# A change to a kernel

A Trainium2 kernel in Tile. Each change is traced through the code before it is run; then its result is given, and at the end why.

## The inputs

From the reference program:

~~~python
D_MODEL = 1024
BATCH = 1
SEQ = 512
DEPTH = 1
CHUNK = 64
GMLP_GROUPS = 8
GMLP_GROUP_DIM = 64
GMLP_WIDTH = GMLP_GROUPS * GMLP_GROUP_DIM
GMLP_BLOCK = 128
DIFF_HEADS = 8
DIFF_QK_DIM = 64
DIFF_V_DIM = 2 * DIFF_QK_DIM
DIFF_QK_WIDTH = DIFF_HEADS * 2 * DIFF_QK_DIM
DIFF_WIDTH = DIFF_HEADS * DIFF_V_DIM
Q_BLOCK = 128
N_GROUPS = 4
EXPERTS_PER_GROUP = 8
N_EXPERTS = N_GROUPS * EXPERTS_PER_GROUP
EXPERT_TOPK = 2
EXPERT_HIDDEN = 512
DISPATCH_BLOCK = 256
ALPHA = (2.0 * DEPTH) ** 0.25
BETA = (8.0 * DEPTH) ** -0.25
LN_EPS = 1e-5
RMS_EPS = 1e-5
OFF_U = 0
OFF_V = OFF_U + GMLP_WIDTH
OFF_Q = OFF_V + GMLP_WIDTH
OFF_K = OFF_Q + DIFF_QK_WIDTH
OFF_VAL = OFF_K + DIFF_QK_WIDTH
OFF_GA = OFF_VAL + DIFF_WIDTH
OFF_GB = OFF_GA + D_MODEL
IN_WIDTH = OFF_GB + D_MODEL
kernel_name = 'hybrid_gmlp_diffattn_hmoe_deepnorm'
~~~

The reference program's inputs, by name, type and shape:

~~~text
x: float32 [1, 512, 1024]
w_in: float32 [1, 1024, 6144]
b_in: float32 [1, 6144]
sg_ln_g: float32 [1, 512]
sg_ln_b: float32 [1, 512]
sg_w: float32 [1, 8, 128, 128]
sg_b: float32 [1, 8, 128]
w_branch_a: float32 [1, 512, 1024]
lam_q1: float32 [1, 64]
lam_k1: float32 [1, 64]
lam_q2: float32 [1, 64]
lam_k2: float32 [1, 64]
subln_g: float32 [1, 128]
w_branch_b: float32 [1, 1024, 1024]
w_out: float32 [1, 1024, 1024]
ln1_g: float32 [1, 1024]
ln1_b: float32 [1, 1024]
w_group: float32 [1, 1024, 4]
b_group: float32 [1, 4]
w_expert: float32 [1, 1024, 32]
b_expert: float32 [1, 32]
w_gate: float32 [1, 32, 1024, 512]
w_up: float32 [1, 32, 1024, 512]
w_down: float32 [1, 32, 512, 1024]
ln2_g: float32 [1, 1024]
ln2_b: float32 [1, 1024]
~~~

## The kernel

This version passes the check below. Parts that the changes do not touch are left out, as marked.

~~~python
import math
from contextlib import ExitStack
import concourse.bass as bass
import concourse.tile as tile
from concourse import mybir
from concourse.bass import ds
from concourse._compat import with_exitstack
# ... lines 8 to 13 stand in the diff
OP = mybir.AluOpType
AX = mybir.AxisListType.X
PS = bass.MemoryType.PSUM
T = 512
D = 1024
NT = 4
HEADS = 8
E = 32
FF = 512
CAP = 64
ALPHA = 2.0 ** 0.25
LAM_INIT = 0.8 - 0.6 * math.exp(-0.3 * 0)
# ... lines 26 to 31 stand in the diff
@with_exitstack
def hybrid_block(ctx: ExitStack, tc: tile.TileContext, x, w_in, b_in, sg_ln_g, sg_ln_b, sg_w, sg_b,
                 w_branch_a, lam_q1, lam_k1, lam_q2, lam_k2, subln_g, w_branch_b, w_out,
                 ln1_g, ln1_b, w_group, b_group, w_expert, b_expert, w_gate, w_up, w_down,
                 ln2_g, ln2_b, out, dbg=None):
    nc = tc.nc
    dbg = dbg or {}
    V, S, G, P = nc.vector, nc.scalar, nc.gpsimd, nc.tensor
    psum = ctx.enter_context(tc.tile_pool(name="psum", bufs=1, space=PS))
    def bank(tag):
        return psum.tile([128, 512], F32, name="ps_" + tag, tag=tag, bufs=4)
# ... lines 43 to 45 left out
    const = ctx.enter_context(tc.tile_pool(name="const", bufs=1, side="left"))
    ident = const.tile([128, 128], F32, name="ident")
    G.memset(ident, 0.0)
    G.affine_select(out=ident, in_=ident, pattern=[[-1, 128]], compare_op=OP.not_equal, fill=1.0,
                    base=0, channel_multiplier=1)
    eps_c = const.tile([128, 1], F32, name="eps_c")
    G.memset(eps_c, EPS)
    def bcast(pool, src, off, n, name, **kw):
        t = pool.tile([128, n], F32, name=name, **kw)
        G.dma_start(t, dram(src, off, [[0, 128], [1, n]]))
        return t
    RS = const.tile([128, NT, E], F32, name="RS")
    LA = const.tile([128, NT, 40], F32, name="LA")
    M8 = const.tile([128, NT, 2, 8], F32, name="M8")
    O1 = const.tile([128, NT, E], F32, name="O1")
    G.memset(LA, -BIG)
    Wm = const.tile([128, NT, E], F32, name="Wm")
    def mkpool(stack, name, side):
        return stack.enter_context(tc.tile_pool(name=name, bufs=1, side=side, reuse_waits="tile"))
    big = mkpool(ctx, "big", "right")
    def slot(tag, dtype=F32, shape=(128, 4, 512)):
# ... lines 67 to 74 stand in the diff
    g1 = ExitStack()
    gp1 = mkpool(g1, "gp1", "left")
    def split(src, hi, lo):
        S.copy(hi, src)
        V.tensor_sub(lo, src, hi.bitcast(F32))
    wcount = [0]
    def wunit(parts, nsplit=3):
        return wsplit(wload(parts), nsplit)
    def wload(parts):
        raw = big.tile([128, 2, 512], F32, name="wraw", tag="raw", bufs=2)
        c = 0
        for src, row0, ld, col0, n in parts:
            nc.sync.dma_start(raw[:, :, c:c + n], dram(src, row0 * ld + col0, [[ld, 128], [128 * ld, 2], [1, n]]))
            c += n
        return raw
    def wsplit(raw, nsplit=3):
        w = slot(f"W{wcount[0] % nsplit}", F32R, [128, 2] + list(raw.shape[1:]))
        wcount[0] += 1
        split(raw, w[:, 0], w[:, 1])
        return w[:, 0], w[:, 1]
    def mm3(o, lh, ll, rh, rl, first, last):
        P.matmul(o, lhsT=lh, rhs=rh, start=first, stop=False)
        P.matmul(o, lhsT=lh, rhs=rl, start=False, stop=False)
        P.matmul(o, lhsT=ll, rhs=rh, start=False, stop=last)
    for i in range(2):
        big.tile([128, 2, 512], F32, name="wraw", tag="raw", bufs=2)
    W_ = [slot(f"W{i}", F32R) for i in range(3)]
    X = [slot(f"X{i}", F32R) for i in range(4)]
    O = [slot(f"O{i}") for i in range(4)]
    xT = [(X[d // 2][:, 2 * (d % 2)], X[d // 2][:, 2 * (d % 2) + 1]) for d in range(8)]
    oT = []
    def load_x(d):
        t = O[d // 4][:, d % 4].rearrange("p (t c) -> p t c", t=NT)
        nc.sync.dma_start(t, dram(x, d * 128, [[D, 128], [128 * D, NT], [1, 128]]))
        return t
    def transpose_x(d, xs):
        pt = bank("w")
        for t in range(NT):
            P.transpose(pt[:, t * 128:(t + 1) * 128], xs[:, t], ident)
        split(pt, *xT[d])
# ... lines 115 to 122 left out
    qp = mkpool(att, "qp", "left")
    ap = mkpool(att, "ap", "left")
    dist = qp.tile([128, 512], F32, name="dist")
    G.iota(dist, pattern=[[-1, 512]], base=384, channel_multiplier=1, allow_small_or_imprecise_dtypes=True)
    S.activation(dist, dist, AF.Abs)
    G.memset(dist[0:64, 448:512], BIG)
    aT = [(ap.tile([128, n], F32R, name=f"aTh{g}"), ap.tile([128, n], F32R, name=f"aTl{g}"))
          for g, n in ((0, 512), (1, 384), (2, 512))]
    for i in range(2):
        G.memset(aT[2][i][:, 0:128].bitcast(F32), 0.0)
    brow = gp1.tile([49, 128], F32, name="brow")
    G.dma_start(brow[0:48, :], dram(b_in, 0, [[128, 48], [1, 128]]))
    G.dma_start(brow[48:49, :], subln_g)
    bcol = const.tile([128, 49], F32, name="bcol")
    sub8 = const.tile([128, 1], F32, name="sub8")
    def bias_columns():
        pb = bank("w")
        P.transpose(pb[:, :49], brow, ident[:49, :49])
        V.tensor_copy(bcol, pb[:, :49])
        V.tensor_scalar(sub8, bcol[:, 48:49], 1.0 - LAM_INIT, None, op0=OP.mult)
    lam = const.tile([128, 1], F32, name="lam")
    lbuf = ap.tile([128, 512], F32, name="lbuf", tag="e30")
    lq = lbuf[:, 0:256].rearrange("p (i c) -> p i c", i=4)
    for i, src in enumerate((lam_q1, lam_k1, lam_q2, lam_k2)):
        G.dma_start(lq[:, i, :], dram(src, 0, [[0, 128], [1, 64]]))
    def lambda_value():
        lscr, lsum, lexp = lbuf[:, 256:320], lbuf[:, 320:322], lbuf[:, 322:324]
        for i in range(2):
            V.scalar_tensor_tensor(lscr, lq[:, 2 * i], 1.0, lq[:, 2 * i + 1], op0=OP.mult, op1=OP.mult,
                                   accum_out=lsum[:, i:i + 1])
        S.activation(lexp, lsum, AF.Exp)
        V.tensor_scalar(lam, lexp[:, 0:1], lexp[:, 1:2], LAM_INIT, op0=OP.subtract, op1=OP.add)
    def project_qkv(u):
        heads = []
        acc = [bank("acc") for _ in range(4)]
        def prepare(k2):
# ... lines 159 to 162 left out
            raw = wload(parts)
            for i in range(2):
                transpose_x(2 * k2 + i, xs[i])
            return wsplit(raw)
        def project(k2, hi, lo):
            for c in range(4):
                for kk in range(2):
                    k = 2 * k2 + kk
                    cs = slice(c * 128, (c + 1) * 128)
                    mm3(acc[c], hi[:, kk, cs], lo[:, kk, cs], xT[k][0], xT[k][1], k == 0, k == 7)
        with ExitStack() as order:
            if u == 0:
                order.enter_context(tc.manual_schedule())
# ... lines 176 to 182 left out
        for j in range(2):
# ... lines 184 to 190 left out
            for ps, bi, hi, lo in ((acc[j], 8 + h, qh, ql), (acc[2 + j], 16 + h, kh, kl)):
                b = bcol[:, bi:bi + 1]
                S.activation(hi, ps, AF.Identity, bias=b)
                V.scalar_tensor_tensor(lo, ps, b, hi.bitcast(F32), op0=OP.add, op1=OP.subtract)
# ... lines 195 to 205 left out
        raw = [bank("acc" if u else "w") for _ in range(2)]
        for k4 in range(2):
            rw = big.tile([128, 4, 256], F32, name="wraw", tag="raw", bufs=2)
            nc.sync.dma_start(rw, dram(w_in, k4 * 512 * 6144 + OFF_VAL + u * 256, [[6144, 128], [128 * 6144, 4], [1, 256]]))
            hi, lo = wsplit(rw)
            for t in range(NT):
                ts = slice(t * 128, (t + 1) * 128)
                o = raw[t // 2][:, (t % 2) * 256:(t % 2) * 256 + 256]
                for kk in range(4):
# ... lines 215 to 225 left out
    def attend(h, QS, K1, kl, vh, vl):
# ... lines 227 to 231 left out
        at = []
# ... lines 233 to 254 left out
        tiles = []
        for g, n in ((0, 512), (1, 384), (2, 384)):
            pt = bank("w")
# ... lines 258 to 276 left out
        S.copy(o32, po)
        return o32
    def mean_squares(o32):
        pm = bank("w")
        for r in range(2):
            sq = [ap.tile([128, T], F32, name="sq", tag=tag) for tag in ("e30", "e31", "bias", "sq")]
            for c in range(4):
                S.activation(sq[c], o32[4 * r + c], AF.Square)
            for c in range(4):
                P.matmul(pm[32 * c:32 * c + 32, :], lhsT=strip[:, r], rhs=sq[c], start=r == 0, stop=r == 1,
                         skip_group_check=True)
        return pm
    def sublayer_norm(o32, pm):
# ... lines 290 to 294 left out
        G.iota(hw[:, 0].rearrange("p (r c) n -> p r c n", r=2), pattern=[[1, 2], [32, 4], [0, 128]], base=0,
               channel_multiplier=-1, allow_small_or_imprecise_dtypes=True)
        V.tensor_scalar(hw[:, 1], hw[:, 0], -16.0, None, op0=OP.is_equal)
        V.scalar_tensor_tensor(hsel, hw[:, 0], 0.0, hw[:, 1], op0=OP.is_equal, op1=OP.add)
# ... lines 299 to 303 left out
        S.activation(rinv[:, 0], pm, AF.Sqrt, bias=eps_c)
        V.reciprocal(rinv[:, 0], rinv[:, 0])
        S.copy(rms, rinv[:, 0])
        S.activation(rinv[:, 1], rms.bitcast(F32), AF.Copy, scale=low[:, 0:1])
        V.scalar_tensor_tensor(rms, rinv[:, 0], low[:, 1:2], rinv[:, 1], op0=OP.mult, op1=OP.add)
        on = []
        for h in range(HEADS):
            pb = bank("w")
            P.matmul(pb, lhsT=hsel[:, h], rhs=rms, start=True, stop=True)
            on.append(gp.tile([128, T], F32, name="on", bufs=2))
            V.scalar_tensor_tensor(on[h], o32[h], sub8, pb, op0=OP.mult, op1=OP.mult)
            if h % 2:
                O[h // 2] = slot(f"O{h // 2}", F32R)
# ... lines 317 to 326 left out
    for part, dst in ((1, vv), (0, uu)):
        if part == 0:
            pm = mean_squares(o32)
        acc = [bank("acc") for _ in range(NT)]
        buv = bcast(gp1, b_in, part * 512, 512, "buv")
        for k2 in range(4):
            hi, lo = wunit([(w_in, k2 * 256, 6144, part * 512, 512)])
            for t in range(NT):
                ts = slice(t * 128, (t + 1) * 128)
                for kk in range(2):
                    k = 2 * k2 + kk
                    mm3(acc[t], xT[k][0][:, ts], xT[k][1][:, ts], hi[:, kk], lo[:, kk], k == 0, k == 7)
        for t in range(NT):
            V.tensor_tensor(dst[:, t], acc[t], buv, op=OP.add)
            S.activation(dst[:, t], dst[:, t], AF.Gelu)
    att.close()
    late = mkpool(ctx, "late", "right")
    Z = [slot(f"Z{i}", F32R) for i in range(2)]
    zT = [(Z[f // 2][:, 2 * (f % 2)], Z[f // 2][:, 2 * (f % 2) + 1]) for f in range(4)]
    slot("E0")
    gm = ExitStack()
    gp = mkpool(gm, "gp", "left")
# ... lines 349 to 353 left out
    sgg = bcast(gp, sg_ln_g, 0, 512, "sgg")
    sgb = bcast(gp, sg_ln_b, 0, 512, "sgb")
    bsr = gp.tile([8, 128], F32, name="bsr")
    G.dma_start(bsr, sg_b[0])
    pb = bank("w")
    P.transpose(pb[:, :8], bsr, ident[:8, :8])
# ... lines 360 to 365 left out
    for g in range(2):
        pt = bank("w")
        for i in range(4):
            P.transpose(pt[:, i * 128:(i + 1) * 128], wsr[:, 4 * g + i, :], ident)
        th = gp.tile([128, 4, 128], F32R, name=f"wsh{g}")
        tl = gp.tile([128, 4, 128], F32R, name=f"wsl{g}")
        split(pt.rearrange("p (a b) -> p a b", a=4), th, tl)
# ... lines 373 to 375 left out
    def norm_stats(pool, src, nchunk, name):
        st = pool.tile([128, nchunk, 6], F32, name=name + "st", bufs=2)
        for i in range(nchunk):
            V.bn_stats(st[:, i], src[:, i * 512:(i + 1) * 512])
        return norm_finish(pool, st, name)
    def norm_finish(pool, st, name):
        mv = pool.tile([128, 2], F32, name=name + "mv", bufs=2)
        V.bn_aggr(mv, st)
        rstd = pool.tile([128, 1], F32, name=name + "rstd", bufs=2)
        S.activation(rstd, mv[:, 1:2], AF.Sqrt, bias=eps_c)
        V.reciprocal(rstd, rstd)
        return mv[:, 0:1], rstd
    for t in range(NT):
        mean, rstd = norm_stats(gp, vv[:, t], 1, "sg")
        V.scalar_tensor_tensor(vv[:, t], vv[:, t], mean, sgg, op0=OP.subtract, op1=OP.mult)
        V.scalar_tensor_tensor(vv[:, t], vv[:, t], rstd, sgb, op0=OP.mult, op1=OP.add)
        split(vv[:, t], vvh[:, t], vvl[:, t])
    for g in range(8):
        pm = bank("w")
        gs = slice(g * 64, (g + 1) * 64)
        po = pm[:, :256].rearrange("p (n c) -> p n c", n=4)
        mm3(po, wsT[g // 4][0][:, g % 4], wsT[g // 4][1][:, g % 4], vvh[:, :, gs], vvl[:, :, gs], True, True)
        V.scalar_tensor_tensor(vv[:, :, gs], po, bs[:, g:g + 1], uu[:, :, gs], op0=OP.add, op1=OP.mult)
    for f in range(4):
        pt = bank("w")
        for t in range(NT):
            P.transpose(pt[:, t * 128:(t + 1) * 128], vv[:, t, f * 128:(f + 1) * 128], ident)
        split(pt, *zT[f])
# ... lines 404 to 406 left out
            nc.sync.dma_start(dbg["zTl"][f], zT[f][1].bitcast(F32))
    gm.close()
    g1.close()
    late2 = mkpool(ctx, "late2", "right")
    hp = mkpool(ctx, "hp", "left")
    h = [hp.tile([128, D], F32, name=f"h{t}") for t in range(NT)]
    sTp = mkpool(ctx, "sTp", "left")
# ... lines 414 to 424 stand in the diff
        if r < 8:
            return dram((w_gate, w_up)[r // 4], (2 * p * D + 256 * (r % 4) + 128 * kk) * FF,
# ... lines 427 to 440 stand in the diff
        if stream[0] is not None:
            if 9 <= stream[0] < 19:
                load_chunks(stream[0] - 7, stream[0] - 6)
            stream[0] += 1
        return raw
    def fm_product(src, ld, col0, kt, rhs, tag):
        acc = [bank(tag) for _ in range(4)]
        for k2 in range(kt // 2):
            hi, lo = wsplit(load_unit([(src, k2 * 256, ld, col0, 512)]))
            for c in range(4):
                cs = slice(c * 128, (c + 1) * 128)
                for kk in range(2):
                    k = 2 * k2 + kk
                    mm3(acc[c], hi[:, kk, cs], lo[:, kk, cs], rhs[k][0], rhs[k][1], k == 0, k == kt - 1)
        return acc
    desc = const.tile([128, 32], F32, name="desc")
    G.iota(desc, pattern=[[-1, 32]], base=32, channel_multiplier=0, allow_small_or_imprecise_dtypes=True)
    eid = const.tile([128, E], F32, name="eid")
    G.iota(eid, pattern=[[1, E]], base=0, channel_multiplier=0, allow_small_or_imprecise_dtypes=True)
    grp = const.tile([128, E], F32, name="grp")
    G.iota(grp.rearrange("p (g e) -> p g e", g=4), pattern=[[1, 4], [0, 8]], base=0, channel_multiplier=0,
           allow_small_or_imprecise_dtypes=True)
    io1 = const.tile([128, CAP], F32, name="io1")
    G.iota(io1, pattern=[[1, CAP]], base=1, channel_multiplier=0, allow_small_or_imprecise_dtypes=True)
    ones_b = const.tile([128, 128], BF, name="ones_b")
    G.memset(ones_b, 1.0)
    tri = const.tile([128, 128], BF, name="tri")
# ... lines 468 to 476 stand in the diff
           allow_small_or_imprecise_dtypes=True)
    wr = rq.tile([128, 8, 100], F32, name="wr")
    G.memset(wr, 0.0)
    G.dma_start(wr[:, :, 32:36], dram(w_group, 0, [[4, 128], [512, 8], [1, 4]]))
    G.dma_start(wr[:, :, 0:32], dram(w_expert, 0, [[32, 128], [128 * 32, 8], [1, 32]]))
    tmp = rp.tile([128, 2, T], F32, name="tmp", tag="t2")[:, 0]
    gbr, ones_f, br = tmp[0:16, 0:128], tmp[:, 128:256], tmp[:, 256:292]
    G.dma_start(gbr[0:8], dram(ln1_g, 0, [[128, 8], [1, 128]]))
    G.dma_start(gbr[8:16], dram(ln1_b, 0, [[128, 8], [1, 128]]))
# ... lines 486 to 498 stand in the diff
            P.matmul(psc[:, :100], lhsT=ones_f, rhs=wr[:, d], start=d == 0, stop=d == 7)
        V.tensor_copy(rs_, psc[:, 0:36])
        V.tensor_add(rc_, psc[:, 64:100], br)
    for n in range(2):
        if n == 1:
            stream[0] = 0
            load_chunks(0, 2)
            for t in range(NT):
                nc.sync.dma_start(h[t], x[0, t * 128:(t + 1) * 128, :])
        part = [rp.tile([128, 2, T], F32, name=f"part{c}", tag=f"t{c}") for c in range(2)]
        pc = [part[c // 2][:, c % 2] for c in range(4)]
        gate = fm_product(w_in, 6144, OFF_GB + n * 512, 8, xT, "acc")
        for c in range(4):
            S.activation(pc[c], gate[c], AF.Sigmoid, bias=bcol[:, 40 + 4 * n + c:41 + 4 * n + c])
        prod = fm_product(w_branch_b, 1024, n * 512, 8, oT, "w")
        for c in range(4):
            V.tensor_mul(pc[c], pc[c], prod[c])
        if n == 0:
            fold_router()
        prod = fm_product(w_branch_a, 1024, n * 512, 4, zT, "acc")
        gate = fm_product(w_in, 6144, OFF_GA + n * 512, 8, xT, "w")
        sgt = rp.tile([128, 2, T], F32, name="sg", tag="t2")
        for c in range(4):
            sg = sgt[:, c % 2]
            S.activation(sg, gate[c], AF.Sigmoid, bias=bcol[:, 32 + 4 * n + c:33 + 4 * n + c])
            V.tensor_mul(sg, sg, prod[c])
            V.tensor_add(pc[c], pc[c], sg)
# ... lines 526 to 535 stand in the diff
        if v < 8:
            raws[v] = load_unit([(w_out, (v % 4) * 256, 1024, (v // 4) * 512, 512)])
    def w_out_split(v):
        if v < 8:
            if v >= 5:
                ring.append(f"W{wcount[0] % 3}")
            units[v] = wsplit(raws.pop(v))
    def out_proj(acc, v, t):
        hi, lo = units[v]
        ts = slice(t * 128, (t + 1) * 128)
        for kk in range(2):
            k = 2 * (v % 4) + kk
            mm3(acc[t], sT[k][0][:, ts], sT[k][1][:, ts], hi[:, kk], lo[:, kk], k == 0, k == 7)
    def residual(acc, n, t):
        hn = h[t][:, n * 512:(n + 1) * 512]
        V.scalar_tensor_tensor(hn, hn, ALPHA, acc[t], op0=OP.mult, op1=OP.add)
    def stats(n, t):
        V.bn_stats(st1[t][:, n], h[t][:, n * 512:(n + 1) * 512])
    def transposes(n, t):
        pt = bank("acc")
        for i in range(4):
            P.transpose(pt[:, i * 128:(i + 1) * 128], h[t][:, n * 512 + i * 128:n * 512 + (i + 1) * 128], ident)
        if t % 2 == 0:
            hTs[n, t // 2] = rp.tile([128, 2, 4, 128], F32, name="hT", tag=f"t{2 if n else t // 2}")
        hT = hTs[n, t // 2][:, t % 2]
        S.copy(hT, pt.rearrange("p (a b) -> p a b", a=4))
        return hT
    def norm_scalars(pool, st, name):
        mv = pool.tile([128, 2], F32, name=name + "mv", bufs=2)
        V.bn_aggr(mv, st)
        rstd = pool.tile([128, 1], F32, name=name + "rstd", bufs=2)
        S.activation(rstd, mv[:, 1:2], AF.Sqrt, bias=eps_c)
        V.reciprocal(rstd, rstd)
        nb = pool.tile([128, 1], F32, name=name + "nb", bufs=2)
        V.tensor_scalar(nb, mv[:, 0:1], rstd, -1.0, op0=OP.mult, op1=OP.mult)
        return rstd, nb
    def logits_mm(t, hT1):
# ... lines 573 to 579 stand in the diff
        V.scalar_tensor_tensor(L[:, :36], pl[:, :36], rstd, u, op0=OP.mult, op1=OP.add)
        if "L" in dbg:
            nc.sync.dma_start(dbg["L"][t], L[:, :36])
        i8 = rq.tile([128, 2, 8], U32, name="i8", bufs=2)
        M = rq.tile([128, E], F32, name="M", bufs=2)
        V.max(out=m8[:, 0], in_=L[:, 32:40])
        V.max_index(out=i8[:, 0], in_max=m8[:, 0], in_values=L[:, 32:40])
        V.tensor_scalar(M, grp, i8[:, 0, 0:1], -BIG, op0=OP.not_equal, op1=OP.mult)
        V.tensor_add(M, M, L[:, 0:32])
        V.max(out=m8[:, 1], in_=M)
        V.max_index(out=i8[:, 1], in_max=m8[:, 1], in_values=M)
        V.tensor_scalar(o1, eid, i8[:, 1, 0:1], None, op0=OP.is_equal)
        V.scalar_tensor_tensor(sel[:, t], eid, i8[:, 1, 1:2], o1, op0=OP.is_equal, op1=OP.add)
    def rank_mm(t):
        pr = bank("acc")
        for s in range(t):
            P.matmul(pr[:, :E], lhsT=ones_b, rhs=sel[:, s], start=s == 0, stop=False)
        P.matmul(pr[:, :E], lhsT=tri, rhs=sel[:, t], start=t == 0, stop=True)
        return pr
    def rank(t, pr):
# ... lines 600 to 610 stand in the diff
                V.tensor_scalar(xe[:, d], src, g, b, op0=OP.mult, op1=OP.add)
        return xe
    def gather0_mm(pg, t):
        for d in range(8):
            P.matmul(pg[d // 4][:, (d % 4) * 128:(d % 4 + 1) * 128], lhsT=h[t][:, d * 128:(d + 1) * 128],
                     rhs=oh0[:, t], start=d % 4 == 0 and t == 0, stop=t == NT - 1,
                     skip_group_check=True)
    def gate_exps():
        gx = const.tile([128, NT, 8], F32, name="gx")
        V.tensor_tensor(gx[:, :, 0:4], LA[:, :, 32:36], M8[:, :, 0, 0:1].to_broadcast([128, NT, 4]), op=OP.subtract)
        V.tensor_sub(gx[:, :, 4:5], M8[:, :, 1, 1:2], M8[:, :, 1, 0:1])
        S.activation(gx[:, :, 0:5], gx[:, :, 0:5], AF.Exp)
        S.activation(warm, eps_c, AF.Silu)
        return gx
    def gate_weights(gx):
        gs, w1, w2 = [const.tile([128, NT], F32, name=n) for n in ("gs", "w1", "w2")]
        V.tensor_reduce(gs, gx[:, :, 0:4], axis=AX, op=OP.add)
        ex = gx[:, :, 4]
        V.scalar_tensor_tensor(w1, ex, 1.0, gs, op0=OP.add, op1=OP.mult)
        V.reciprocal(w1, w1)
        V.tensor_mul(w2, w1, ex)
        wb = const.tile([128, NT, E], F32, name="wb")
        V.tensor_sub(wb, sel, O1)
        V.tensor_mul(wb, wb, w2[:, :, None].to_broadcast([128, NT, E]))
        V.tensor_mul(O1, O1, w1[:, :, None].to_broadcast([128, NT, E]))
        V.tensor_add(Wm, O1, wb)
# ... lines 637 to 644 stand in the diff
        rstd, nb = norm_scalars(rq, st1[t], "l1")
        u = rq.tile([128, 36], F32, name="u", bufs=2)
        V.scalar_tensor_tensor(u, rs_, nb, rc_, op0=OP.mult, op1=OP.add)
        S.activation(h[t], h[t], AF.Identity, bias=nb, scale=rstd)
        return rstd, u
    for v in range(2):
        w_out_load(v)
# ... lines 652 to 655 left out
    with tc.manual_schedule():
        S.activation(warm, eps_c, AF.Sqrt)
        acc0 = [bank("acc") for _ in range(NT)]
# ... lines 659 to 663 left out
        acc1 = [bank("w") for _ in range(NT)]
# ... lines 665 to 673 left out
        load_chunks(12, 15)
        ready, hT1, pl = {}, {}, {}
# ... lines 676 to 680 left out
        for t in range(NT):
# ... lines 682 to 685 left out
            if t >= 1:
                pl[t - 1] = logits_mm(t - 1, hT1[t - 1])
            residual(acc1, 1, t)
            stats(1, t)
            if t >= 1:
                if t == 2:
                    oh0 = rp.tile([128, 2, NT, CAP * 2], F32, name="oh0", tag="t0")[:, 0]
                if t >= 2:
                    rank_of(t - 2)
                choose(t - 1, pl[t - 1], *ready[t - 1])
        load_chunks(15, 17)
        t = NT - 1
        pg = [bank("w"), bank("w")]
        half1(t)
        gather0_mm(pg, 0)
        pl[t] = logits_mm(t, hT1[t])
        rank_of(t - 1)
        choose(t, pl[t], *ready[t])
        gx = gate_exps()
        gather0_mm(pg, 1)
# ... lines 706 to 757 stand in the diff
        for t in range(NT):
            P.matmul(pi[:, :8], lhsT=ohf[:, t], rhs=aux[:, t, p], start=t == 0, stop=t == NT - 1)
        tid = mw.tile([128, 1], F32, name="tid", bufs=2)
        ws = mw.tile([128, 1], F32, name="ws", bufs=2)
        V.tensor_reduce(tid, pi[:, 0:2], axis=AX, op=OP.add)
        V.tensor_reduce(ws[0:64], pi[0:64, 2:5], axis=AX, op=OP.add)
        V.tensor_reduce(ws[64:128], pi[64:128, 5:8], axis=AX, op=OP.add)
        return tid, ws
    def token_hot(tid):
# ... lines 767 to 792 stand in the diff
        if po is None:
            po = bank("acc")
        for k in ks:
            for j in range(2):
                P.matmul(po[j * 64:(j + 1) * 64, :], lhsT=hT[:, k, j * 64:(j + 1) * 64],
                         rhs=chunk(p, 8 + 2 * n, j, k), start=k == 0, stop=k == 3,
                         skip_group_check=True)
        if ks[-1] != 3:
            return po
        oh = mw.tile([128, 512], F32R, name="ohi", tag="ohi", bufs=2)
        ol = mw.tile([128, 512], F32R, name="olo", tag="olo", bufs=2)
        S.activation(oh, po, AF.Copy, scale=ws)
# ... lines 805 to 817 stand in the diff
            wov = mw.tile([128, NT, E], F32, name="wov")
            V.scalar_tensor_tensor(wov, RS, float(CAP), Wm, op0=OP.is_gt, op1=OP.mult)
            ecur = mw.tile([128, 1], F32, name="ecur")
            V.memset(ecur, float(E + 1))
            with tc.For_i(0, E, 1) as e:
                V.tensor_scalar(ecur, ecur, -1.0, None, op0=OP.add)
                ce = nc.values_load(cnti[0:1, ds(e, 1)], min_val=0, max_val=T)
                with tc.If(ce > CAP):
                    for t in range(NT):
                        wc = mw.tile([128, 1], F32, name="wc")
                        scr = mw.tile([128, E], F32, name="oscr")
                        V.scalar_tensor_tensor(scr, desc, ecur, wov[:, t], op0=OP.is_equal, op1=OP.mult, accum_out=wc)
                        hx = [mw.tile([128, 4, 128], F32, name="hx", tag="olo", bufs=2) for _ in range(2)]
                        for d2 in range(2):
# ... lines 832 to 844 stand in the diff
                                for c in range(2):
                                    cs = slice(c * 256, (c + 1) * 256)
                                    w = mw.tile([128, 1, 256], F32, name="ow")
                                    nc.sync.dma_start(w, src[0][ds(e, 1), k * 128:(k + 1) * 128, cs]
# ... lines 849 to 855 stand in the diff
                                for c in range(2):
                                    cs = slice(n * 512 + c * 256, n * 512 + (c + 1) * 256)
                                    w = mw.tile([128, 1, 256], F32, name="ow")
                                    nc.sync.dma_start(w, w_down[0][ds(e, 1), k * 128:(k + 1) * 128, cs]
                                                      .rearrange("o p f -> p o f"))
                                    P.matmul(po[:, c * 256:(c + 1) * 256], lhsT=aT[:, k], rhs=w[:, 0],
                                             start=k == 0 and c == 0, stop=k == 3, skip_group_check=True)
                            yn = y[t][:, n * 512:(n + 1) * 512]
                            V.scalar_tensor_tensor(yn, po, wc, yn, op0=OP.mult, op1=OP.add)
    st2 = [mw.tile([128, 2, 6], F32, name=f"st2{t}") for t in range(NT)]
    cnti = const.tile([1, E + 1], I32, name="cnti")
    def counts():
        pn = bank("w")
        for t in range(NT):
            P.matmul(pn[:32, :E], lhsT=ones_b[:, :32], rhs=sel[:, t], start=t == 0, stop=t == NT - 1)
        V.tensor_copy(cnti[:, :E], pn[0:1, :E])
        V.tensor_reduce(cnti[:, E:E + 1], pn[0:1, :E], axis=AX, op=OP.max)
    warm2 = mw.tile([128, 1], F32, name="warm2")
    def ln2_params():
        l2 = slot(ring[12 * (E // 2) % len(ring)])
        for i, src in enumerate((ln2_g, ln2_b)):
            nc.sync.dma_start(l2[:, 2 * i:2 * i + 2], dram(src, 0, [[0, 128], [512, 2], [1, 512]]))
        return l2
    def y_banks():
        pc = [bank("w") for _ in range(NT)]
        for t in range(NT):
            P.matmul(pc[t], lhsT=ident, rhs=y[t][:, 512:], start=True, stop=False, skip_group_check=True)
        return pc
    last = {}
    def finish(l2, pc, ohT, oh, ol):
        for t in range(NT):
            ts = slice(t * 128, (t + 1) * 128)
            P.matmul(pc[t], lhsT=ohT[:, ts], rhs=oh, start=False, stop=False, skip_group_check=True)
            P.matmul(pc[t], lhsT=ohT[:, ts], rhs=ol, start=False, stop=True, skip_group_check=True)
        mv2 = mw.tile([128, NT, 2], F32, name="mv2")
        sc = mw.tile([128, NT, 2], F32, name="sc")
        def deviation(t):
            V.bn_stats(st2[t][:, 1], pc[t])
            V.bn_aggr(mv2[:, t], st2[t])
            S.activation(sc[:, t, 0:1], mv2[:, t, 1:2], AF.Sqrt, bias=eps_c)
        def scalars(t):
            V.reciprocal(sc[:, t, 0:1], sc[:, t, 0:1])
            V.tensor_scalar(sc[:, t, 1:2], mv2[:, t, 0:1], sc[:, t, 0:1], -1.0, op0=OP.mult, op1=OP.mult)
        def normalise(t, n):
            cs = slice(n * 512, (n + 1) * 512)
            S.activation(y[t][:, cs], pc[t] if n else y[t][:, cs], AF.Identity, bias=sc[:, t, 1:2], scale=sc[:, t, 0:1])
        def affine(eng, t, n):
            cs = slice(n * 512, (n + 1) * 512)
            eng.tensor_mul(y[t][:, cs], y[t][:, cs], l2[:, n])
            eng.tensor_add(y[t][:, cs], y[t][:, cs], l2[:, 2 + n])
            nc.sync.dma_start(out[0, t * 128:(t + 1) * 128, cs], y[t][:, cs])
# ... lines 907 to 917 left out
    def pair(p, gu, ohf, nxt):
        tid, ws = slot_info(p, ohf)
        sl = glu(*gu)
        pg, xe = None, None
        if p + 1 < E // 2:
            pg = [bank("acc"), bank("acc")]
            gather_mm(pg, nxt, 0, 2)
        else:
            S.activation(warm2, eps_c, AF.Sqrt)
        hT = glu_transpose(sl, "w" if p < E // 2 - 1 else "acc")
        if p:
            ohT = token_hot(tid)
        if pg:
            gather_mm(pg, nxt, 2, 4)
        o0 = down(p, 0, hT, ws)
        if pg:
            gather_mm(pg, nxt, 4, 6)
        if p == E // 2 - 1:
            last["l2"] = ln2_params()
            po = down(p, 1, hT, ws, None, (0, 1))
            combine(p, 0, ohT, *o0, tag="acc")
            for t in range(NT):
                V.bn_stats(st2[t][:, 0], y[t][:, 0:512])
            finish(last["l2"], last["pc"], ohT, *down(p, 1, hT, ws, po, (2, 3)))
            return None, None, None, None
        if p:
            combine(p, 0, ohT, *o0)
        o1 = down(p, 1, hT, ws)
        load_chunks(12 * p + 8 + AHEAD, 12 * (p + 1) + AHEAD)
        if pg:
            gather_mm(pg, nxt, 6, 8)
            xe = evacuate(pg)
        if not p:
            ohT = token_hot(tid)
            combine(p, 0, ohT, *o0)
        combine(p, 1, ohT, *o1)
        if p == 0:
            counts()
        nx2 = one_hot(p + 2) if p + 2 < E // 2 else None
        if p == E // 2 - 2:
            last["pc"] = y_banks()
        if pg and p != OVERFLOW_AFTER:
# ... lines 960 to 970 stand in the diff
                scale_h(G, t, n)
        scale_h(V, NT - 1, 1)
        tok1 = mv.tile([128, T], F32, name="tok1", tag="tok1")
        G.iota(tok1, pattern=[[1, T]], base=1, channel_multiplier=0, allow_small_or_imprecise_dtypes=True)
        for p in range(OVERFLOW_AFTER + 1):
            gu, ohf, nxt, xe = pair(p, gu, ohf, nxt)
    if "RS" in dbg:
# ... lines 978 to 980 left out
    with tc.manual_schedule():
        gu = gate_up(OVERFLOW_AFTER + 1, xe)
        for p in range(OVERFLOW_AFTER + 1, E // 2):
            gu, ohf, nxt, xe = pair(p, gu, ohf, nxt)
_INS = ['x', 'w_in', 'b_in', 'sg_ln_g', 'sg_ln_b', 'sg_w', 'sg_b', 'w_branch_a', 'lam_q1', 'lam_k1', 'lam_q2',
        'lam_k2', 'subln_g', 'w_branch_b', 'w_out', 'ln1_g', 'ln1_b', 'w_group', 'b_group', 'w_expert', 'b_expert',
        'w_gate', 'w_up', 'w_down', 'ln2_g', 'ln2_b']
_OUTS = [((1, 512, 1024), 'float32')]
def kernel(**inputs):
# ... lines 990 to 996 stand in the diff
        arrays[f"in_{name}_dram"] = a
        args.append(nc.dram_tensor(f"in_{name}_dram", a.shape, mybir.dt.from_np(a.dtype), kind="ExternalInput").ap())
    for i, (shape, dtype) in enumerate(_OUTS):
        dt = mybir.dt.from_np(_np.dtype(dtype))
        args.append(nc.dram_tensor(f"out_{i}_dram", shape, dt, kind="ExternalOutput").ap())
    with tile.TileContext(nc) as tc:
        hybrid_block(tc, *args)
# ... lines 1004 to 1006 left out
~~~

## The check

Each version is built for the chip and then run in the instruction-level simulator with its race detector on. The run must end, and the outputs must be finite and agree with the reference within bounds. A version can fail by a data race, a semaphore race, a deadlock, NaN or inf, wrong values, a read of memory that it has not written, or a refusal by the build. The simulator fills memory that was never written with NaN and refuses most reads of bytes that still belong to an earlier tile. Tile gives a tile its slot at its first write; tiles of one tag take their slots in the order in which the code first writes them, while other ready work may be reordered; a deadlock over slots is found when the kernel is built.

## Change 1, to the kernel above

~~~diff
--- before.py
+++ after.py
@@ -8,6 +8,7 @@
 F32 = mybir.dt.float32
 F32R = mybir.dt.float32r
 BF = mybir.dt.bfloat16
+F16 = mybir.dt.float16
 I32 = mybir.dt.int32
 U32 = mybir.dt.uint32
 AF = mybir.ActivationFunctionType
@@ -26,6 +27,8 @@
 EPS = 1e-5
 BIG = 1e30
 OVERFLOW_AFTER = 12
+HSCALE, WSCALE = 2.0 ** 10, 2.0 ** 14
+SCRATCH = 2048
 OFF_Q, OFF_K, OFF_VAL, OFF_GA, OFF_GB = 1024, 2048, 3072, 4096, 5120
 def dram(ap, offset, dims):
     return bass.AP(tensor=ap.tensor, offset=ap.offset + offset, ap=dims)
@@ -67,8 +70,10 @@
         pool = big
         if tag in ("Z0", "Z1", "E0"):
             pool = late
-        elif tag == "E1":
+        elif tag in ("E1", "E2"):
             pool = late2
+        elif tag == "E3":
+            pool = late3
         elif tag[0] == "S":
             pool = sTp
         return pool.tile(list(shape), dtype, name="s" + tag, tag=tag)
@@ -414,11 +419,12 @@
     S_ = [slot(f"S{i}", F32R) for i in range(4)]
     sT = [(S_[f // 2][:, 2 * (f % 2)], S_[f // 2][:, 2 * (f % 2) + 1]) for f in range(8)]
     slot("E1")
+    slot("E2")
     mv = mkpool(ctx, "mv", "left")
     p4 = ExitStack()
     rp = mkpool(p4, "rp", "left")
     rq = mkpool(p4, "rq", "left")
-    ring = ["E0", "E1", "O0", "O1", "O2", "O3", "Z0", "Z1", "X0", "X1", "X2", "X3", "S0", "S1"]
+    ring = ["E0", "E1", "E2", "O0", "O1", "O2", "O3", "Z0", "Z1", "X0", "X1", "X2", "X3", "S0", "S1"]
     chunks = {}
     def chunk_src(i, kk):
         p, r = divmod(i, 12)
@@ -427,14 +433,19 @@
                         [[FF, 128], [D * FF, 2], [1, FF]])
         return dram(w_down, (2 * p * FF + 256 * (r % 2) + 128 * kk) * D + 512 * ((r - 8) // 2),
                     [[D, 128], [FF * D, 2], [1, 512]])
+    def halves(tag):
+        if tag == "raw":
+            return [big.tile([128, 2, 512], F32, name="craw", tag="raw", bufs=2) for _ in range(2)]
+        c = slot(tag, F32, (128, 2, 2, 512))
+        return [c[:, kk] for kk in range(2)]
     def load_chunks(i0, i1):
         for i in range(i0, min(i1, 12 * (E // 2))):
             if i not in chunks:
-                chunks[i] = slot(ring[i % len(ring)], F32, (128, 2, 2, 512))
+                chunks[i] = halves(ring[i % len(ring)])
                 for kk in range(2):
-                    nc.sync.dma_start(chunks[i][:, kk], chunk_src(i, kk))
+                    nc.sync.dma_start(chunks[i][kk], chunk_src(i, kk))
     def chunk(p, r, j, k):
-        return chunks[12 * p + r + k // 2][:, k % 2, j]
+        return chunks[12 * p + r + k // 2][k % 2][:, j]
     stream = [None]
     def load_unit(parts):
         raw = wload(parts)
@@ -468,9 +479,9 @@
     G.affine_select(out=tri, in_=ones_b, pattern=[[1, 128]], compare_op=OP.is_gt, fill=0.0, base=0,
                     channel_multiplier=-1)
     sel = const.tile([128, NT, E], BF, name="sel")
-    identb = const.tile([128, 128], BF, name="identb")
+    identb = const.tile([128, 128], F16, name="identb")
     V.tensor_copy(identb, ident)
-    aux = const.tile([128, NT, E // 2, 8], BF, name="aux")
+    aux = const.tile([128, NT, E // 2, 8], F16, name="aux")
     for t in range(NT):
         G.memset(aux[:, t, :, 1], float(128 * t))
     G.iota(aux[:, :, :, 0], pattern=[[0, NT], [0, E // 2]], base=1, channel_multiplier=1,
@@ -486,13 +497,15 @@
     G.dma_start(br[:, 32:36], dram(b_group, 0, [[0, 128], [1, 4]]))
     G.dma_start(br[:, 0:32], dram(b_expert, 0, [[0, 128], [1, 32]]))
     rs_, rc_ = rq.tile([128, 36], F32, name="rs"), rq.tile([128, 36], F32, name="rc")
-    gbc = const.tile([128, 16], F32, name="gbc")
+    gbc = const.tile([128, 3, 8], F32, name="gbc")
     def fold_router():
         pgb = bank("acc")
         P.transpose(pgb[:, :16], gbr, ident[:16, :16])
-        V.tensor_copy(gbc, pgb[:, :16])
-        V.tensor_tensor(wr[:, :, 64:100], wr[:, :, 0:36], gbc[:, 8:16, None].to_broadcast([128, 8, 36]), op=OP.mult)
-        V.tensor_tensor(wr[:, :, 0:36], wr[:, :, 0:36], gbc[:, 0:8, None].to_broadcast([128, 8, 36]), op=OP.mult)
+        V.tensor_copy(gbc[:, 0], pgb[:, 0:8])
+        V.tensor_scalar(gbc[:, 1], gbc[:, 0], 1.0 / HSCALE, None, op0=OP.mult)
+        V.tensor_copy(gbc[:, 2], pgb[:, 8:16])
+        V.tensor_tensor(wr[:, :, 64:100], wr[:, :, 0:36], gbc[:, 2, :, None].to_broadcast([128, 8, 36]), op=OP.mult)
+        V.tensor_tensor(wr[:, :, 0:36], wr[:, :, 0:36], gbc[:, 0, :, None].to_broadcast([128, 8, 36]), op=OP.mult)
         G.memset(ones_f, 1.0)
         psc = bank("acc")
         for d in range(8):
@@ -526,10 +539,13 @@
             split(pc[c], *sT[4 * n + c])
     st1 = [rq.tile([128, 2, 6], F32, name=f"st1{t}") for t in range(NT)]
     warm = rq.tile([128, 1], F32, name="warm")
-    lg = [bcast(mv, ln1_g, n * 512, 512, f"lg{n}", tag=("sl", "ohT")[n]) for n in range(2)]
-    lb = [bcast(mv, ln1_b, n * 512, 512, f"lb{n}", tag=("hT", "tok1")[n]) for n in range(2)]
-    for v in lg + lb:
-        G.tensor_scalar(v, v, ALPHA, None, op0=OP.mult)
+    lgb0 = mv.tile([128, 2, 512], F32, name="lgb0", tag="xh")
+    lg = [lgb0[:, 0], mv.tile([128, 512], F32, name="lg1", tag="ohT")]
+    lb = [lgb0[:, 1], mv.tile([128, 512], F32, name="lb1", tag="tok1")]
+    for n in range(2):
+        for v, src in ((lg[n], ln1_g), (lb[n], ln1_b)):
+            G.dma_start(v, dram(src, n * 512, [[0, 128], [1, 512]]))
+            G.tensor_scalar(v, v, ALPHA, None, op0=OP.mult)
     hT0, hTs = {}, {}
     raws, units = {}, {}
     def w_out_load(v):
@@ -573,7 +589,7 @@
         pl = bank("acc")
         for d in range(8):
             src = hT0[t] if d < 4 else hT1
-            P.matmul(pl[:, :100], lhsT=src[:, d % 4], rhs=wr[:, d], start=d == 0, stop=d == 7)
+            P.matmul(pl[:, :36], lhsT=src[:, d % 4], rhs=wr[:, d, 0:36], start=d == 0, stop=d == 7)
         return pl
     def choose(t, pl, rstd, u):
         L, m8, o1 = LA[:, t], M8[:, t], O1[:, t]
@@ -600,11 +616,12 @@
         V.scalar_tensor_tensor(RS[:, t], pr[:, :E], 1.0, sel[:, t], op0=OP.add, op1=OP.mult)
         V.tensor_tensor(oh0[:, t].rearrange("p (e s) -> p e s", e=2), io1[:, None, :].to_broadcast([128, 2, CAP]),
                         RS[:, t, 0:2, None].to_broadcast([128, 2, CAP]), op=OP.is_equal)
-    def evacuate(pg):
-        xe = big.tile([128, 8, 128], F32, name="xe", tag="raw", bufs=2)
+    def evacuate(pg, first=False):
+        pool, tag = (rp, "t1") if first else (mv, "xh")
+        xe = pool.tile([128, 8, 128], F32, name="xe", tag=tag)
         for d in range(8):
             src = pg[d // 4][:, (d % 4) * 128:(d % 4 + 1) * 128]
-            g, b = gbc[:, d:d + 1], gbc[:, 8 + d:9 + d]
+            g, b = gbc[:, 0 if first else 1, d:d + 1], gbc[:, 2, d:d + 1]
             if d < 4:
                 S.activation(xe[:, d], src, AF.Identity, bias=b, scale=g)
             else:
@@ -637,8 +654,8 @@
         flat = lambda v: v.rearrange("p t e -> p (t e)")
         ax = aux.rearrange("p t q j -> p (t q) j")[:, :, 2:8].rearrange("p q (e j) -> p q e j", j=3)
         wv, rv = [flat(v).rearrange("p (q e) -> p q e", e=2) for v in (Wm, wb)]
-        V.tensor_copy(ax[:, :, :, 0], wv)
-        V.tensor_sub(rv, wv, ax[:, :, :, 0])
+        V.tensor_scalar(ax[:, :, :, 0], wv, WSCALE, None, op0=OP.mult)
+        V.scalar_tensor_tensor(rv, wv, WSCALE, ax[:, :, :, 0], op0=OP.mult, op1=OP.subtract)
         V.tensor_copy(ax[:, :, :, 1], rv)
         V.tensor_sub(ax[:, :, :, 2], rv, ax[:, :, :, 1])
     def norm1(t):
@@ -706,52 +723,53 @@
         gather0_mm(pg, 2)
         rank_of(t)
         gather0_mm(pg, 3)
-        xe = evacuate(pg)
+        xe = evacuate(pg, True)
+    def gate_up(p, xe):
+        pg, pu = bank("acc"), bank("acc")
+        for o, base in ((pg, 0), (pu, 4)):
+            for k in range(8):
+                for j in range(2):
+                    P.matmul(o[j * 64:(j + 1) * 64, :], lhsT=xe[:, k, j * 64:(j + 1) * 64],
+                             rhs=chunk(p, base, j, k), start=k == 0, stop=k == 7,
+                             skip_group_check=True)
+        if p:
+            load_chunks(12 * p + AHEAD, 12 * p + 8 + AHEAD)
+        return pg, pu
+    with tc.manual_schedule():
+        gu = gate_up(0, xe)
+    ring += ["raw", "E3"]
     AHEAD = len(ring)
     p4.close()
+    late3 = mkpool(ctx, "late3", "right")
+    slot("E3")
     mw = mkpool(ctx, "mw", "left")
-    hs = []
-    for i in range(4):
-        if i < 2:
-            g = sTp.tile([128, 4, D], BF, name=f"hs{i}", tag=f"S{2 + i}")
-        elif i == 2:
-            g = big.tile([128, 2, D], BF, name="hs2", tag="raw", bufs=2)
-        else:
-            g = mw.tile([128, 2, D], BF, name="hs3")
-        hs += [g[:, j] for j in range(4 if i < 2 else 2)]
-    hs = [hs[3 * t:3 * t + 3] for t in range(NT)]
+    HS = [sTp.tile([128, 4, D], F16, name=f"hs{i}", tag=f"S{2 + i}") for i in range(2)]
+    hs = {}
     y = h
     for tag in ("ohi", "olo"):
         for i in range(2):
             mw.tile([128, 512], F32, name=tag, tag=tag, bufs=2)
     for i in range(2):
-        mw.tile([128, NT, 2, CAP], BF, name="oh", tag="oh", bufs=2)
-    def split_h(t0):
-        halves = [(t, slice(n * 512, (n + 1) * 512)) for t in (t0, t0 + 1) for n in range(2)]
-        r1 = [mw.tile([128, 512], F32, name="r1", tag=("ohi", "olo")[i // 2], bufs=2) for i in range(4)]
-        for t, cs in halves:
-            S.copy(hs[t][0][:, cs], h[t][:, cs])
-        for i, (t, cs) in enumerate(halves):
-            V.tensor_sub(r1[i], h[t][:, cs], hs[t][0][:, cs])
-        for i, (t, cs) in enumerate(halves):
-            S.copy(hs[t][1][:, cs], r1[i])
-        for i, (t, cs) in enumerate(halves):
-            V.tensor_sub(hs[t][2][:, cs], r1[i], hs[t][1][:, cs])
+        mw.tile([128, NT, 2, CAP], F16, name="oh", tag="oh", bufs=2)
+    def split_h(t):
+        hs[t] = [HS[t // 2][:, 2 * (t % 2) + j] for j in range(2)]
+        S.activation(hs[t][0], h[t], AF.Copy, scale=HSCALE)
+        V.scalar_tensor_tensor(hs[t][1], h[t], HSCALE, hs[t][0], op0=OP.mult, op1=OP.subtract)
     def scale_h(eng, t, n):
         cs = slice(n * 512, (n + 1) * 512)
         eng.tensor_mul(y[t][:, cs], h[t][:, cs], lg[n])
         eng.tensor_add(y[t][:, cs], y[t][:, cs], lb[n])
     def one_hot(p):
-        oh = mw.tile([128, NT, 2, CAP], BF, name="oh", tag="oh", bufs=2)
+        oh = mw.tile([128, NT, 2, CAP], F16, name="oh", tag="oh", bufs=2)
         V.tensor_tensor(oh, io1[:, None, None, :].to_broadcast([128, NT, 2, CAP]),
                         RS[:, :, 2 * p:2 * p + 2, None].to_broadcast([128, NT, 2, CAP]), op=OP.is_equal)
         return oh.rearrange("p t e s -> p t (e s)")
     def gather_mm(pg, ohf, d0, d1):
         for d in range(d0, d1):
             for t in range(NT):
-                for j in range(3):
+                for j in range(2):
                     P.matmul(pg[d // 4][:, (d % 4) * 128:(d % 4 + 1) * 128], lhsT=hs[t][j][:, d * 128:(d + 1) * 128],
-                             rhs=ohf[:, t], start=d % 4 == 0 and t == 0 and j == 0, stop=t == NT - 1 and j == 2,
+                             rhs=ohf[:, t], start=d % 4 == 0 and t == 0 and j == 0, stop=t == NT - 1 and j == 1,
                              skip_group_check=True)
     def slot_info(p, ohf):
         pi = bank("w" if p < E // 2 - 1 else "acc")
@@ -767,26 +785,18 @@
         ohT = mv.tile([128, T], F32R, name="ohT", tag="ohT")
         V.tensor_scalar(ohT, tok1, tid, None, op0=OP.is_equal)
         return ohT
-    def gate_up(p, xe):
-        pg, pu = bank("acc"), bank("acc")
-        for o, base in ((pg, 0), (pu, 4)):
-            for k in range(8):
-                for j in range(2):
-                    P.matmul(o[j * 64:(j + 1) * 64, :], lhsT=xe[:, k, j * 64:(j + 1) * 64],
-                             rhs=chunk(p, base, j, k), start=k == 0, stop=k == 7,
-                             skip_group_check=True)
-        load_chunks(12 * p + AHEAD, 12 * p + 8 + AHEAD)
-        return pg, pu
-    def glu(pg, pu):
-        sl = mv.tile([128, FF], F32, name="sl", tag="sl")
-        S.activation(sl, pg, AF.Silu)
-        V.tensor_mul(sl, sl, pu)
-        return sl
-    def glu_transpose(sl, tag="w"):
+    def glu(pg, pu, scale=1.0 / WSCALE, sh=None):
+        if sh is None:
+            sh = mv.tile([128, 2, FF], F32, name="sh", tag="xh")
+            sh = [sh[:, 0], sh[:, 1]]
+        S.activation(sh[0], pg, AF.Silu)
+        V.scalar_tensor_tensor(sh[0], sh[0], scale, pu, op0=OP.mult, op1=OP.mult)
+        return sh
+    def glu_transpose(sh, tag="w"):
         pt = bank(tag)
         for f in range(4):
-            P.transpose(pt[:, f * 128:(f + 1) * 128], sl[:, f * 128:(f + 1) * 128], ident)
-        hT = mv.tile([128, 4, 128], F32, name="hT", tag="hT")
+            P.transpose(pt[:, f * 128:(f + 1) * 128], sh[0][:, f * 128:(f + 1) * 128], ident)
+        hT = sh[1].rearrange("p (a b) -> p a b", a=4)
         S.copy(hT, pt.rearrange("p (a b) -> p a b", a=4))
         return hT
     def down(p, n, hT, ws, po=None, ks=range(4)):
@@ -805,13 +815,15 @@
         V.scalar_tensor_tensor(ol, po, ws, oh.bitcast(F32), op0=OP.mult, op1=OP.subtract)
         return oh, ol
     def combine(p, n, ohT, oh, ol, tag="w"):
-        for t in range(NT):
-            pc = bank(tag)
-            ts = slice(t * 128, (t + 1) * 128)
-            P.matmul(pc, lhsT=ohT[:, ts], rhs=oh, start=True, stop=False)
-            P.matmul(pc, lhsT=ohT[:, ts], rhs=ol, start=False, stop=True)
-            yn = y[t][:, n * 512:(n + 1) * 512]
-            V.tensor_add(yn, yn, pc)
+        group = 4 if tag == "w" else 2
+        for t0 in range(0, NT, group):
+            pcs = {t: bank(tag) for t in range(t0, t0 + group)}
+            for i, o in enumerate((oh, ol)):
+                for t in pcs:
+                    P.matmul(pcs[t], lhsT=ohT[:, t * 128:(t + 1) * 128], rhs=o, start=i == 0, stop=i == 1)
+            for t in pcs:
+                yn = y[t][:, n * 512:(n + 1) * 512]
+                V.tensor_add(yn, yn, pcs[t])
     def overflow():
         mx = nc.values_load(cnti[0:1, E:E + 1], min_val=0, max_val=T)
         with tc.If(mx > CAP):
@@ -832,13 +844,13 @@
                             pt = bank("w")
                             for i in range(4):
                                 d = 4 * d2 + i
-                                for j in range(3):
+                                for j in range(2):
                                     P.matmul(pt[:, i * 128:(i + 1) * 128], lhsT=hs[t][j][:, d * 128:(d + 1) * 128],
-                                             rhs=identb, start=i == 0 and j == 0, stop=j == 2, skip_group_check=True)
+                                             rhs=identb, start=i == 0 and j == 0, stop=j == 1, skip_group_check=True)
                             for i in range(4):
                                 d = 4 * d2 + i
-                                V.tensor_scalar(hx[d2][:, i], pt[:, i * 128:(i + 1) * 128], gbc[:, d:d + 1],
-                                                gbc[:, 8 + d:9 + d], op0=OP.mult, op1=OP.add)
+                                V.tensor_scalar(hx[d2][:, i], pt[:, i * 128:(i + 1) * 128], gbc[:, 1, d:d + 1],
+                                                gbc[:, 2, d:d + 1], op0=OP.mult, op1=OP.add)
                         pgu = [bank("acc"), bank("acc")]
                         for k in range(8):
                             for src, o in ((w_gate, pgu[0]), (w_up, pgu[1])):
@@ -849,7 +861,8 @@
                                                       .rearrange("o p f -> p o f"))
                                     P.matmul(o[:, cs], lhsT=hx[k // 4][:, k % 4], rhs=w[:, 0],
                                              start=k == 0 and c == 0, stop=k == 7, skip_group_check=True)
-                        aT = glu_transpose(glu(*pgu))
+                        sh = [mw.tile([128, 512], F32, name="osh", tag="ohi", bufs=2) for _ in range(2)]
+                        aT = glu_transpose(glu(*pgu, 1.0, sh))
                         for n in range(2):
                             po = bank("acc")
                             for k in range(4):
@@ -960,11 +973,11 @@
             gu = gate_up(p + 1, xe)
         return gu, nxt, nx2, xe
     with tc.manual_schedule():
-        gu = gate_up(0, xe)
+        load_chunks(0, AHEAD + 8)
         gate_weights(gx)
         ohf = one_hot(0)
-        split_h(0)
-        split_h(2)
+        for t in range(NT):
+            split_h(t)
         nxt = one_hot(1)
         for n in range(2):
             for t in range(NT - n):
@@ -990,7 +1003,7 @@
     import numpy as _np
     import concourse.bacc as _bacc
     from concourse.bass_utils import run_bass_kernel_spmd as _run
-    nc = _bacc.Bacc("TRN2", target_bir_lowering=False, num_devices=1)
+    nc = _bacc.Bacc("TRN2", target_bir_lowering=False, num_devices=1, dynamic_dma_scratch_size=SCRATCH)
     arrays, args = {}, []
     for name in _INS:
         a = _np.ascontiguousarray(inputs[name])
~~~

### Trace

1. Hunks in order.
- Constants: `F16`, `HSCALE` = 2^10, `WSCALE` = 2^14, `SCRATCH` = 2048.
- `slot`: E2 goes to `late2`, E3 to the new right-side pool `late3`.
- `ring` starts with 15 tags, E2 inserted third.
- `halves` lets a chunk be one 8 KiB slot or two 4 KiB "raw" tiles; `chunk` indexes `[k % 2][:, j]`.
- `identb`, `aux`, `oh` and `hs` become fp16. `gbc` becomes [128,3,8] (g, g/HSCALE, b).
- lg/lb move to tags xh, ohT, tok1. Logits use 36 columns.
- `evacuate` writes rp "t1" first, then mv "xh".
- The aux weights are scaled. `gate_up(0)` moves before `p4.close()`. raw and E3 join the ring.
- `split_h` gives two fp16 parts; gather and overflow loops use j in 0..1.
- `glu`/`glu_transpose` share one xh tile; overflow uses ohi tiles. `combine` groups 4 banks of "w" or 2 of "acc".
- `load_chunks(0, AHEAD + 8)`; Bacc gets a smaller DMA scratch.

2. Space. Do the extra slots fit? The old limit is 224 − 16 KiB; the SBUF section of the Trainium skill attributes those 16 KiB to the SWDGE descriptor carveout. With 2048 bytes kept, the limit grows by 14336 bytes. In the rp/rq phase growth is E2 8192 + gbc 32 = 8224 bytes; mv stays 8 KiB (sl, ohT, hT, tok1 at 2 KiB each, now xh 4 + ohT 2 + tok1 2). In the mw phase growth is 8192 (E2) + 8192 (E3) + 32 − 4096 (`hs3` gone) = 12320 bytes; `osh` uses tag ohi, 2048 bytes as before. Both are below 14336, and the older version fitted, so both phases fit.

3. Is 2048 bytes enough for gpsimd DMAs? The largest printed one is the w_expert load, 128×8 = 1024 runs, 64 data descriptors per engine over 16 engines. Rings lie in 16 partitions each for rx and tx; 2048 bytes at 16 per descriptor is 128 per partition. One such DMA fits if a partition serves one engine. The exact ring rule is not stated in the Trainium skill, so a small risk stays.

4. Ring in the prologue. Order: E0 E1 E2 O0–O3 Z0 Z1 X0–X3 S0 S1 (0..14), then three W names from `w_out_split` for v = 5, 6, 7 (15..17), then raw (18), E3 (19); AHEAD = 20. Stream steps 9..18 load chunks 2..11. Chunk 2 takes the fresh E2, and every tag O0..X2 is now asked for one step later than before, so no reader is overtaken. `load_chunks(12, 15)` takes X3, S0, S1, where previously S0, S1 and a W were taken; X3 is asked for later than before. `load_chunks(15, 17)` takes the first two W. During growth `i % len(ring)` is i, since i ≤ 14 while the length is at least 15. Closed.

5. Steady ring. `load_chunks(0, 28)` adds 17..27: Wc, the raw pair, E3, then slots 0..7, whose chunks 0..7 were read by `gate_up(0)`, issued before. Pair 0 loads 28..31 after both downs, replacing chunks 8..11. `gate_up(1)` loads 32..39 over 12..19, its own just-read chunks. Pair p repeats this: i+20 replaces i. The raw tag gets exactly two tiles per chunk with bufs=2, and all `wraw` loads precede them. Last: `ring[192 % 20]` = X3, which held chunk 172, that is pair 14, r = 4, read by `gate_up(14)`; `ln2_params` runs in pair 15. The chunk slots are never held by the waiter itself.

6. `chunk` shapes: `c[:, kk]` is [128,2,512], `[:, j]` is [128,512]; the raw tile gives the same. The DMA source dims [128],[2],[512] match.

7. `late3` and `AHEAD` are read by closures before assignment? `gate_up(0)` skips its load by `if p:`, and nothing calls `slot("E3")` before `late3 = mkpool(...)`. E3 may lie over old rq bytes; those tiles' last readers (choose(3), the scalars) wait on no later chunk, so SP's wait ends.

8. First xe in rp t1: the tag held `hTs[0,1]` for t = 2, 3, read by `logits_mm(2)` and `(3)`, both issued before `evacuate(pg, True)`. Its size is 4096 bytes, same as t1. Its reader `gate_up(0)` is issued before `p4.close()`, so mw tiles over it wait for a release that is reachable.

9. Tag xh, one buffer. Sequence: lgb0, sh(0), xe(1), sh(1), xe(2)... sh(0) waits for the n = 0 `scale_h` on G, which waits for the `split_h` calls, earlier on S and V, and for other earlier work such as `gather0_mm`. `evacuate` comes after `down(p, 1, ...)`, the last reader of `hT` = sh[1]. sh(p+1) waits for `gate_up(p+1)`, whose matmuls precede it. In pair 12 xe(13) stays live through overflow; could overflow's glu need xh? It passes `sh` from ohi, and hx holds olo, so no cycle. ohT and tok1 first writes follow `scale_h(V, NT - 1, 1)`.

10. PSUM. `combine` on "w" takes all four banks: pi and the transpose bank were released by the reduces and `S.copy`, and the V adds are queued before later V work. `y_banks` comes after `combine(14,1)`. Pair 15 uses "acc": the open `po` takes one, the groups take two, at most 3 of 4 held; the second group needs one more bank, freed by adds already issued. Each accumulator has its own bank, start at i = 0 and stop at i = 1. This satisfies the PSUM section's warning in the Trainium skill about one `first_mm` clearing another open group's bits. gather shares a bank among four d columns but sets start only at `d % 4 == 0 and t == 0 and j == 0`. Overflow does likewise with `i == 0 and j == 0`.

11. Scales. hs0 + hs1 = 1024·h; gather yields 1024·h, times gbc[:,1] = g/1024, plus b in gbc[:,2]. The first gather reads fp32 h and uses gbc[:,0]. Overflow uses rows 1 and 2. A normalised row of 1024 is at most about 32, so 32768 is below the fp16 limit 65504. Two fp16 parts hold about 22 bits.

12. Weights: aux 2..7 hold 2^14·w in three parts, at most 16384; `wb` as scratch comes after its use in Wm. ws is 2^14·w and `glu` multiplies by 2^-14, which cancel through the linear down product. Overflow uses scale 1.0 with `wc` from unscaled Wm. The token columns 1..128 and 0..384 are exact in fp16, and their sum forms in fp32. `one_hot`, aux, hs and identb are all fp16 where paired; `sel` stays with the bf16 `ones_b` and `tri`.

13. Router: `gbc[:, 2]` multiplies before wr[:, :, 0:36] is overwritten. psc still uses 100 columns for rs and rc; pl is written and read only in its first 36. `glu` has one PSUM input (pu) beside SBUF sh, legal for VectorE. `split_h` reads only SBUF.

14. `split_h`: HS[0] rows 0..3 serve t = 0, 1, HS[1] serves t = 2, 3, each written whole before the gathers. S2 and S3 were last read by out_proj. `scale_h` overwrites h after both reads, with the dependency tracked.

15. Weighing: no fault was found. The riskiest new access is xh shared by xe and sh/hT, closed by `evacuate(pg)` standing after `down(p, 1, hT, ws)` and by overflow's own `sh`. What remains is the reduced scratch and the space margin. A pass is forecast.

Verdict before the run: it passes the check (chance of passing: 83 in 100).

### Result

The version passed the check.

## Why change 1 passed

A near version deadlocked:

~~~text
DeadlockException: Deadlock detected!
Tile sh_7432 (needed by I-7270, BassTileConditionalBlock from kernel.py::826) is waiting for a slot of tag 'xh' of pool 'mv' (bufs=1); all of that tag's slots are held by xe_7228.
Tile sW0_8099 (needed by I-8100, InstDMACopy from kernel.py::446) is waiting for a slot of tag 'W0' of pool 'big' (bufs=1); all of that tag's slots are held by sW0_6848.
If the tiles on a line above must be live at the same time, raise bufs= for their tag or give some of them another tag.
  line 1011, in kernel: with tile.TileContext(nc) as tc:
~~~

From that version to this one:

~~~diff
--- before.py
+++ after.py
@@ -786,14 +786,16 @@
         V.tensor_scalar(ohT, tok1, tid, None, op0=OP.is_equal)
         return ohT
-    def glu(pg, pu, scale=1.0 / WSCALE):
-        sh = mv.tile([128, 2, FF], F32, name="sh", tag="xh")
-        S.activation(sh[:, 0], pg, AF.Silu)
-        V.scalar_tensor_tensor(sh[:, 0], sh[:, 0], scale, pu, op0=OP.mult, op1=OP.mult)
+    def glu(pg, pu, scale=1.0 / WSCALE, sh=None):
+        if sh is None:
+            sh = mv.tile([128, 2, FF], F32, name="sh", tag="xh")
+            sh = [sh[:, 0], sh[:, 1]]
+        S.activation(sh[0], pg, AF.Silu)
+        V.scalar_tensor_tensor(sh[0], sh[0], scale, pu, op0=OP.mult, op1=OP.mult)
         return sh
     def glu_transpose(sh, tag="w"):
         pt = bank(tag)
         for f in range(4):
-            P.transpose(pt[:, f * 128:(f + 1) * 128], sh[:, 0, f * 128:(f + 1) * 128], ident)
-        hT = sh[:, 1].rearrange("p (a b) -> p a b", a=4)
+            P.transpose(pt[:, f * 128:(f + 1) * 128], sh[0][:, f * 128:(f + 1) * 128], ident)
+        hT = sh[1].rearrange("p (a b) -> p a b", a=4)
         S.copy(hT, pt.rearrange("p (a b) -> p a b", a=4))
         return hT
@@ -814,12 +816,13 @@
         return oh, ol
     def combine(p, n, ohT, oh, ol, tag="w"):
-        pcs = [bank(tag) for _ in range(NT)]
-        for i, o in enumerate((oh, ol)):
-            for t in range(NT):
-                P.matmul(pcs[t], lhsT=ohT[:, t * 128:(t + 1) * 128], rhs=o, start=i == 0, stop=i == 1)
-        for t in range(NT):
-            pc = pcs[t]
-            yn = y[t][:, n * 512:(n + 1) * 512]
-            V.tensor_add(yn, yn, pc)
+        group = 4 if tag == "w" else 2
+        for t0 in range(0, NT, group):
+            pcs = {t: bank(tag) for t in range(t0, t0 + group)}
+            for i, o in enumerate((oh, ol)):
+                for t in pcs:
+                    P.matmul(pcs[t], lhsT=ohT[:, t * 128:(t + 1) * 128], rhs=o, start=i == 0, stop=i == 1)
+            for t in pcs:
+                yn = y[t][:, n * 512:(n + 1) * 512]
+                V.tensor_add(yn, yn, pcs[t])
     def overflow():
         mx = nc.values_load(cnti[0:1, E:E + 1], min_val=0, max_val=T)
@@ -859,5 +862,6 @@
                                     P.matmul(o[:, cs], lhsT=hx[k // 4][:, k % 4], rhs=w[:, 0],
                                              start=k == 0 and c == 0, stop=k == 7, skip_group_check=True)
-                        aT = glu_transpose(glu(*pgu, 1.0))
+                        sh = [mw.tile([128, 512], F32, name="osh", tag="ohi", bufs=2) for _ in range(2)]
+                        aT = glu_transpose(glu(*pgu, 1.0, sh))
                         for n in range(2):
                             po = bank("acc")
~~~

The riskiest place is the one-buffer tag `xh`. `evacuate(pg)` in `pair` writes `xe` there. When `p == OVERFLOW_AFTER`, the next `gate_up` is skipped, so `xe` stays live across the overflow code until `gate_up(OVERFLOW_AFTER + 1, xe)` reads it.

In the near version the overflow path called `glu_transpose(glu(*pgu, 1.0))`, and `glu` always took a new `xh` tile. The message shows this: `sh_7432`, needed by the conditional block I-7270, waits for `xh`, held by `xe_7228`. The only reader that would release it likely comes after the block. The `W0` line is likely a consequence: a later chunk load waits for a slot whose readers stand behind the same block.

Here overflow passes its own pair, `sh = [mw.tile(... tag="ohi", bufs=2) for _ in range(2)]`, so `xh` is not requested. The ordinary path is safe because `evacuate(pg)` follows `down(p, 1, hT, ws)`, the last reader of `sh[1]`.

The other changed place is `combine` in the last pair. `po` stays open on an `acc` bank, so four more banks would make five against `bufs=4`. `group = 4 if tag == "w" else 2` avoids that; the message does not name this case (not run alone).

The deciding rule comes from the message: a tile waits while all slots of its tag are held.

On a chip. No chip run of this version is shown, and a pass in the simulator leaves that open.

The trace in hindsight. The forecast was right. Step 9 decided it: it asked whether overflow's `glu` needs `xh` while `xe(13)` is live and closed it with the `ohi` tiles.

Step 4 is false in "i ≤ 14 while the length is at least 15": `load_chunks(15, 17)` also runs before the ring is complete, so i reaches 16, as the same step says; the slots stay W names.

Step 10 is false in "at most 3 of 4 held": the second group's first bank can be taken while `po` and the first group's two are held, so 4 may be.

The pass settles, for the build and simulator, step 3's doubt about the 2048-byte scratch and step 2's space sum. Step 4 also rested on left-out calls of `w_out_split`.

To carry over. When two kinds of tile are merged onto a tag with one buffer, check every caller of the function that allocates it, including a conditional path that runs while the other kind is still waiting for its reader.
